# A change to a kernel

A Trainium2 kernel in raw Bass. Each change is traced through the code before it is run; then its result is given, and at the end why.

## The inputs

From the reference program:

~~~python
D_MODEL = 1024
BATCH = 1
SEQ = 512
DEPTH = 1
GRID_W = 64
CTX_LEN = 256
HEAD_DIM = 64
BRANCH_W = 256
N_BRANCH = 4
A_HQ = 4
A_HKV = 2
C_HQ = 4
C_HKV = 2
WINDOW = 128
Q_BLOCK = 128
F_GROUPS = 4
F_GROUP_W = 64
G_HEADS = 4
G_DK = 64
G_DV = 64
G_CHUNK = 32
N_EXPERTS = 16
N_GROUPS = 4
EXPERTS_PER_GROUP = N_EXPERTS // N_GROUPS
TOP_K = 2
D_EXPERT = 256
ROPE_THETA = 10000.0
EPS = 1e-6
MOD_CHUNKS = 6
IN_WIDTHS = (
    A_HQ * HEAD_DIM, A_HKV * HEAD_DIM, A_HKV * HEAD_DIM,
    F_GROUPS * F_GROUP_W,
    C_HQ * HEAD_DIM, C_HKV * HEAD_DIM, C_HKV * HEAD_DIM,
    G_HEADS * G_DK, G_HEADS * G_DK, G_HEADS * G_DK,
    G_HEADS * G_DV, G_HEADS * G_DV,
    N_BRANCH * D_MODEL,
)
IN_SPLITS = tuple(int(v) for v in np.cumsum(IN_WIDTHS)[:-1])
IN_COLS = int(sum(IN_WIDTHS))
kernel_name = 'hybrid_gated_branch_dit_trunk'
_drawn_inputs = setup_inputs
def setup_inputs(seed: int = 0) -> dict:
    key = jax.random.key(seed)
    ks = jax.random.split(key, 24)
    f32 = jnp.float32
    def nrm(k, shape, fan_in, gain=1.0):
        return jax.random.normal(k, shape, f32) * (gain * fan_in ** -0.5)
    def gain_vec(k, shape):
        return 1.0 + 0.05 * jax.random.normal(k, shape, f32)
    return {
        'x': jax.random.normal(ks[0], (BATCH, SEQ, D_MODEL), f32),
        'c': jax.random.normal(ks[1], (BATCH, D_MODEL), f32),
        'ctx': jax.random.normal(ks[2], (BATCH, CTX_LEN, D_MODEL), f32),
        'c_ctx': jax.random.normal(ks[3], (D_MODEL,), f32),
        'mod_w': nrm(ks[4], (DEPTH, D_MODEL, MOD_CHUNKS * D_MODEL), D_MODEL, 0.5),
        'mod_b': 0.01 * jax.random.normal(ks[5], (DEPTH, MOD_CHUNKS * D_MODEL), f32),
        'norm1_g': gain_vec(ks[6], (DEPTH, D_MODEL)),
        'norm2_g': gain_vec(ks[7], (DEPTH, D_MODEL)),
        'w_in': nrm(ks[8], (DEPTH, D_MODEL, IN_COLS), D_MODEL),
        'qnorm_a': gain_vec(ks[9], (DEPTH, HEAD_DIM)),
        'knorm_a': gain_vec(ks[10], (DEPTH, HEAD_DIM)),
        'qnorm_c': gain_vec(ks[11], (DEPTH, HEAD_DIM)),
        'knorm_c': gain_vec(ks[12], (DEPTH, HEAD_DIM)),
        'sink_c': 0.5 * jax.random.normal(ks[13], (DEPTH, C_HQ), f32),
        'hgrn_lb_logits': 0.5 * jax.random.normal(ks[14], (2, DEPTH, G_HEADS * G_DK), f32),
        'hgrn_onorm_g': gain_vec(ks[15], (DEPTH, G_DV)),
        'w_branch': nrm(ks[16], (DEPTH, N_BRANCH, BRANCH_W, D_MODEL), BRANCH_W),
        'w_out': nrm(ks[17], (DEPTH, D_MODEL, D_MODEL), D_MODEL),
        'router_w': nrm(ks[18], (D_MODEL, N_EXPERTS), D_MODEL),
        'router_b': 0.01 * jax.random.normal(ks[19], (N_EXPERTS,), f32),
        'moe_w1': nrm(ks[20], (DEPTH, N_EXPERTS, D_MODEL, D_EXPERT), D_MODEL),
        'moe_w3': nrm(ks[21], (DEPTH, N_EXPERTS, D_MODEL, D_EXPERT), D_MODEL),
        'moe_w2': nrm(ks[22], (DEPTH, N_EXPERTS, D_EXPERT, D_MODEL), D_EXPERT),
    }
def setup_inputs(seed=0):
    import zlib
    import numpy as np
    out = dict(_drawn_inputs(seed))
    spreads = {}
    factors = {'ctx': 3.568,
     'qnorm_a': 7.944,
     'knorm_a': 8.0,
     'qnorm_c': 7.936,
     'knorm_c': 7.038,
     'sink_c': 8.0,
     'hgrn_onorm_g': 4.815}
    for name, (base, spread) in spreads.items():
        noise = np.random.default_rng([zlib.crc32(name.encode()), seed]).standard_normal(out[name].shape)
        drawn = base * np.exp(spread * noise) if base else spread * noise
        out[name] = jnp.asarray(drawn.astype(out[name].dtype))
    for name, factor in factors.items():
        out[name] = (out[name] * factor).astype(out[name].dtype)
    return out
~~~

## The kernel

This version passes the check below. Parts that the changes do not touch are left out, as marked.

~~~python
from contextlib import ExitStack
import numpy as np
import concourse.bass as bass
from concourse import mybir
ALU = mybir.AluOpType
ACT = mybir.ActivationFunctionType
AX = mybir.AxisListType
F32 = mybir.dt.float32
P = 128
D = 1024
KD = D // P
SEQ, CTX = 512, 256
XT, CT = SEQ // P, CTX // P
NT = XT + CT
HD = 64
BW = 256
NB = 4
CH = 32
NCH = P // CH
NE, NG = 16, 4
FE = 256
GATE0 = 2560
EPS = 1e-6
SCALE = HD ** -0.5
NEG = -1e30
CW = 512
RING = 3
GRID_W = 64
TABLE = ["ident", "tri_fw", "tri_bw", "rem_fw", "rem_bw", "win_prev", "win_next", "before", "ones", "iota"]
IND = len(TABLE) * P
LOW = IND + NCH
DFT = LOW + 16
TOK = DFT + 256
EOFF = TOK + 2 * XT
TABW = EOFF + NE
CAP = P
LOADS = ([("mod", c) for c in range(4)]
# ... lines 38 to 40 left out
N_LOADS = len(LOADS)
GATE_ORDER = [3, 1, 0, 2]
def proj_groups():
    out = []
    for n, load in enumerate(LOADS):
        if load[0] != "in":
            continue
        c = load[1]
        if c == 1:
            out += [(n, c, "feat", ft) for ft in range(2)] + [(n, c, "tok", t) for t in range(XT)]
        else:
            out += [(n, c, "tok", t) for t in [4, 5, 0, 1, 2, 3]]
    return out
def gate_steps():
    return [(b, half, j, LOADS.index(("gate", b, half))) for b in GATE_ORDER for half in range(2) for j in range(4)]
def gate_bank(g):
    if 8 <= g <= 16:
        return 6, 1
    return (0 if g % 2 else 6), 2
def fillers():
    out = []
    for g in range(8, 16):
        out += [(g, 0), None, (g, 1), None]
    return out
def attention_units():
    return [(0, h, t) for h in range(4) for t in range(XT)] + [(2, h, t) for h in range(4) for t in range(XT)]
def unit_keys(br, t):
    if br == 0:
        return list(range(NT)), 0
    return [4, 5] + list(range(max(0, t - 1), min(XT - 1, t + 1) + 1)), 256
def build(nc, A, out):
    ctx = ExitStack()
    with ctx:
        def sb(name, shape):
            return ctx.enter_context(nc.sbuf_tensor(name, shape, F32))
        def sem(name):
            return ctx.enter_context(nc.semaphore(name))
# ... lines 78 to 96 left out
        slot_of = ctx.enter_context(nc.sbuf_tensor("slot_of", [P, XT, 2], mybir.dt.int32))
        tokb = ctx.enter_context(nc.sbuf_tensor("tokb", [P, 2 * XT], mybir.dt.bfloat16))
        tok_of = ctx.enter_context(nc.sbuf_tensor("tok_of", [P, NE], mybir.dt.int32))
        extra = ctx.enter_context(nc.sbuf_tensor("extra", [P, 1], mybir.dt.int32))
        xd = nc.dram_tensor("xd", (SEQ, D), F32, kind="Internal").ap()
        ye = nc.dram_tensor("ye", (NE * P, D), F32, kind="Internal").ap()
        arena = sb("arena", [P, 49152])
        def region(at, *shape):
            n = int(np.prod(shape))
            v = arena[:, at:at + n]
            if len(shape) == 1:
                return v
            names = "abcd"[:len(shape)]
            return v.rearrange(f"p ({' '.join(names)}) -> p {' '.join(names)}", **dict(zip(names, shape)))
        SLOT = (KD + 2) * CW
        R_RING, R_HT, R_HC, R1 = 0, 15360, 19456, 21504
        R_YT, R_QK, R_V, R_G = 27648, 31744, 36352, 37888
# ... lines 114 to 125 left out
        H = region(R_G + 6656, 4, 18, HD)
# ... lines 127 to 145 left out
        PT = region(R1 + 1536, 2, 768)
# ... lines 147 to 162 left out
        PICKS = 4
        pick = region(R_HT + 3072, PICKS * XT * P // 2).bitcast(mybir.dt.bfloat16).rearrange("p (a t n) -> p a t n", a=PICKS, t=XT)
        ys = region(R_YT, 2, D)
        sl = region(R_YT + 2048, 2 * P)
# ... lines 167 to 169 left out
        WE = KD * FE
# ... lines 171 to 177 left out
        ps = ctx.enter_context(nc.psum_tensor("ps", [P, 8, 512], F32))
        def const(name):
            i = TABLE.index(name) * P
            return tab[:, i:i + P]
# ... lines 182 to 192 left out
        xT_done, cT_done, hT_x, hT_c = sem("xT_done"), sem("cT_done"), sem("hT_x"), sem("hT_c")
        pj_mm, pj_done, qk_zero = sem("pj_mm"), sem("pj_done"), sem("qk_zero")
        lb_zero, lb_exp, dve_step, act_step, pool_step = sem("lb_zero"), sem("lb_exp"), sem("dve_step"), sem("act_step"), sem("pool_step")
        f_ready, log_ready, cum_done, ex_ready, kq_ready = sem("f_ready"), sem("log_ready"), sem("cum_done"), sem("ex_ready"), sem("kq_ready")
# ... lines 197 to 211 left out
        xs_done, pos_mm, route_ready, slot_step = sem("xs_done"), sem("pos_mm"), sem("route_ready"), sem("slot_step")
        pick_ready, pick_mm, tok_ready, tok_step = sem("pick_ready"), sem("pick_mm"), sem("tok_ready"), sem("tok_step")
        hg_in = [sem(f"hg_in{i}") for i in range(2)]
        ys_out = [sem(f"ys_out{i}") for i in range(2)]
# ... lines 216 to 221 left out
        root_ask, root_done = sem("root_ask"), sem("root_done")
        groups = proj_groups()
        units = attention_units()
        NU = len(units)
        order1 = [4, 5, 0, 1, 2, 3]
        fw_tiles, bw_tiles = [4, 5, 0, 1, 2, 3], [5, 4, 3, 2, 1, 0]
        def last_group(chunk):
            return max(g for g, x in enumerate(groups) if x[1] == chunk) + 1
        def ring_value(n):
            return sum(32 if LOADS[m][0] == "gate" else 16 for m in range(n % RING, n + 1, RING))
        def used_value(n):
            return n // RING + 1
        gates = gate_steps()
        fill = fillers()
        N_OUT = LOADS.index(("out", 0))
        mods_late = [n for n, x in enumerate(LOADS) if x[0] == "mod"][4:]
        def mod_acc(m):
            return (macc if m < 3 else gtmp)[:, m % 2, :]
        def extra_rounds(eng, body):
            eng.wait_ge(route_ready, 1)
            n = eng.value_load(extra[0:1, 0:1], min_val=0, max_val=3)
            with eng.If(n > 0):
                with eng.Fori(1, n + 1) as r:
                    body(r)
        def over_experts(eng, body):
            body(0, 0)
            with eng.Fori(0, NE // 4 - 1) as i:
                for o in range(1, 5):
                    body(i, o)
            for o in range(1, 4):
                body(NE // 4 - 1, o)
        def is_last(i, o):
            return isinstance(i, int) and 4 * i + o == NE - 1
        def nth(r, i, o, period=1):
            return (NE // period) * r + (4 // period) * i + (o // period + 1)
        def state_slot(i):
            return i - 7 if i >= 8 else (17 if i % 2 else 0)
        block = ctx.enter_context(nc.Block())
        @block.sync
        def _(sp):
# ... lines 262 to 278 left out
            def rowview(a):
                return a.rearrange("(k p) -> k p", p=P)
# ... lines 281 to 319 left out
            def load_expert(q, e):
                e = bass.ds(e, 1)
                sp.dma_start(w13[q][:, 0], A["moe_w1"][0, e].rearrange("e (k p) f -> p (e k) f", p=P)).then_inc(moe_in[q], 16)
                sp.dma_start(w13[q][:, 1], A["moe_w3"][0, e].rearrange("e (k p) f -> p (e k) f", p=P)).then_inc(moe_in[q], 16)
                for f in range(2):
                    sp.dma_start(w2[q][f], A["moe_w2"][0, e, f * P:(f + 1) * P].rearrange("e p d -> p (e d)")).then_inc(moe_in[q], 16)
# ... lines 326 to 341 left out
            load_expert(3, 3)
            def weights(r, first=0):
                with sp.Fori(first, NE // 4) as i:
                    for q in range(4):
                        sp.wait_ge(y_mm, NE * r + 4 * i + (q - 3))
                        load_expert(q, 4 * i + q)
            os = out[0].rearrange("(t p) d -> t p d", p=P)
            def store(r):
                for t in range(XT):
                    sp.wait_ge(add_done, 2 * XT * r + 2 * (t + 1))
                    sp.dma_start(os[t], xr[:, t]).then_inc(out_done, 16)
                sp.wait_ge(out_done, 16 * XT * r + 16 * XT)
            def further(r):
                weights(r)
                store(r)
            weights(0, first=1)
            store(0)
            extra_rounds(sp, further)
        @block.tensor
        def _(pe):
            def mm(o, l, r, start, stop):
                return nc.tensor.matmul(o, l, r, start=start, stop=stop, skip_group_check=True)
            def turn(o, i, n=P):
                return nc.tensor.transpose(o, i, ident[0:n, 0:n])
# ... lines 366 to 380 left out
            def mod_sum(m):
                pe.wait_ge(macc_ready, m + 1)
                for j in range(4):
                    last = mm(ps[:, 5, 4 * m + j:4 * m + j + 1], mod_acc(m)[:, j * P:(j + 1) * P], const("ones")[:, 0:1], True, True)
                last.then_inc(macc_mm, 1)
# ... lines 386 to 398 left out
            def proj(g):
                n, c, kind, t = groups[g]
                slot = n % RING
                pe.wait_ge(ring_in[slot], ring_value(n))
                if g >= 2:
                    pe.wait_ge(pj_done, g - 1)
                bank = 6 + g % 2
                lo, hi = {0: (256, 512), 2: (0, 256), 4: (0, 256)}.get(c, (0, 512)) if t >= XT else {1: (256, 512)}.get(c, (0, 512))
# ... lines 407 to 414 left out
                last.then_inc(pj_mm, 1)
                if g + 1 == len(groups) or groups[g + 1][0] != n:
                    pe.wait_ge(pj_mm, g + 1)
                    nc.tensor.sem_inc(ring_used[slot], 1)
# ... lines 419 to 460 left out
            def chunk_att(t):
                if t >= 1:
                    pe.wait_ge(attm_ready, t)
                for d in range(2):
                    for h in range(4):
                        r, pair = (h % 2) * HD, h // 2
                        at = d * 256 + pair * P
                        last = mm(ps[:, h % 2, at:at + P], kinT[t][r:r + HD, 2 * d + pair, :],
                                  qinT[r:r + HD, t, 2 * d + pair, :], True, True)
                last.then_inc(att_done, 1)
            def chunk_out(t):
# ... lines 472 to 489 left out
                last.then_inc(o_done, 1)
            def gate_part(g, part):
                b, half, j, n = gates[g]
                bank, flight = gate_bank(g)
                at = j * P
                if part == 0:
                    pe.wait_ge(ring_in[n % RING], ring_value(n))
                    if g >= flight:
                        pe.wait_ge(th_ready, g - flight + 1)
                for k in range(4 * part, 4 * part + 4):
                    last = mm(ps[:, bank, :], ring[:, n % RING, k, at:at + P], hT[:, k, :], k == 0, k == KD - 1)
                if part == 0:
                    return
                if g >= flight:
                    pe.wait_ge(gm_ready, g - flight + 1)
                for k in range(2):
                    last = mm(ps[:, bank + 1, :], ring[:, n % RING, KD + k, at:at + P], yT[:, b, k, :], k == 0, k == 1)
                last.then_inc(gate_mm, 1)
                if j == 3:
                    pe.wait_ge(gate_mm, g + 1)
                    nc.tensor.sem_inc(ring_used[n % RING], 1)
            def gate(g):
                gate_part(g, 0)
                gate_part(g, 1)
            def turn_y(j, bank):
                y, ft = (yG, yA, yC)[j // 2], j % 2
                for t in range(XT):
                    last = turn(ps[:, bank, t * P:(t + 1) * P], y[:, t, ft * P:(ft + 1) * P])
                last.then_inc(yT_mm, 1)
            pe.wait_ge(hT_x, KD)
            pe.wait_ge(hT_c, KD)
            pe.wait_ge(table_in, 16)
            for g in range(12):
                proj(g)
                if g == 9:
                    mod_sum(0)
            for i in range(NT):
                log_sums(i)
                proj(12 + i)
                turn_qk_in(i)
                if i in (0, 4):
                    mod_sum(1 + i // 4)
            for pos in range(NT):
                proj(18 + pos)
                chunk_kv(pos)
            chunk_att(0)
            for t in range(XT):
                if t < 3:
                    proj(24 + 2 * t)
                    proj(25 + 2 * t)
                chunk_out(t)
                if t + 1 < XT:
                    chunk_att(t + 1)
                if t < 3:
                    mod_sum(3 + t)
            pe.wait_ge(yG_ready, XT)
            for j in range(2):
                turn_y(j, 2 + 2 * j)
            pe.wait_ge(yT_ready, 2)
            for g in range(4):
                gate(g)
            for t in range(XT):
                if t >= 2:
                    pe.wait_ge(gcs_ready, t - 1)
                for ft in range(2):
                    last = mm(ps[:, 2 + 2 * (t % 2), ft * 256:(ft + 1) * 256], fuT[:, ft, t * P:(t + 1) * P],
                              tab[:, DFT:DFT + 256], True, True)
                last.then_inc(fgc_done, 1)
            pe.wait_ge(gcs_ready, XT)
            pe.wait_ge(dft_in, 16)
            for ft in range(2):
                for s in range(XT):
                    for c in range(2):
                        last = mm(ps[:, 2 + 2 * ft, :], gcs[:, s, ft * 256 + c * P:ft * 256 + (c + 1) * P],
                                  dftL[:, c, s, :], s == 0 and c == 0, s == XT - 1 and c == 1)
                last.then_inc(yF_done, 1)
            for g in range(4, 8):
                gate(g)
                if g in (5, 7):
                    mod_sum(6 + g // 7)
            pe.wait_ge(rope_done, XT)
            pe.wait_ge(qk_norm, NT)
            pe.wait_ge(yF_ready, 2)
            pairs = [0, 2, 6, 8, 4, 10]
            for j in range(7):
                if j >= 2:
# ... lines 576 to 583 left out
            def scores(u):
# ... lines 585 to 590 left out
                S = ps[:, 2 * (u % 2):2 * (u % 2) + 2, :].rearrange("p b n -> p (b n)")
# ... lines 592 to 604 left out
            def turn_probs(u):
                br, h, t = units[u]
                tiles, _ = unit_keys(br, t)
                pe.wait_ge(p_ready, u + 1)
                for i in range(len(tiles)):
                    last = turn(ps[:, 2 * (u % 2) + i // 4, (i % 4) * P:(i % 4 + 1) * P], Pr[:, u % 2, i * P:(i + 1) * P])
                last.then_inc(pt_mm, 1)
            def probs_v(u):
                br, h, t = units[u]
                tiles, _ = unit_keys(br, t)
                pe.wait_ge(pt_act, u + 1)
                pe.wait_ge(pt_dve, u + 1)
                if u >= 1:
                    pe.wait_ge(y_norm, u)
                at = (P if br else 0) + (h // 2) * HD
                for i, kt in enumerate(tiles):
                    last = mm(ps[:, 4, 0:HD], PT[:, u % 2, i * P:(i + 1) * P], v[:, kt, at:at + HD],
                              i == 0, i == len(tiles) - 1)
                last.then_inc(pv_done, 1)
            pe.wait_ge(qkT_ready, 7)
# ... lines 625 to 627 left out
            for u in range(NU):
# ... lines 629 to 631 left out
                if u >= 1:
                    probs_v(u - 1)
                if u < len(fill) and fill[u]:
                    gate_part(*fill[u])
            probs_v(NU - 1)
            pe.wait_ge(y_norm, NU)
# ... lines 638 to 651 left out
            def w_out(t):
                for half in range(2):
                    n, m = N_OUT + half, 2 * t + half
                    pe.wait_ge(ring_in[n % RING], ring_value(n))
                    if m >= 2:
                        pe.wait_ge(wo_add, m - 1)
                    for k in range(KD):
                        last = mm(ps[:, m % 2, :], merged[:, k, t * P:(t + 1) * P], ring[:, n % RING, k, :], k == 0, k == KD - 1)
                    last.then_inc(wo_mm, 1)
            def turn_x2(t):
                pe.wait_ge(xn2_done, t + 1)
                if t >= 2:
                    pe.wait_ge(h2T_act, t - 1)
                    pe.wait_ge(h2T_dve, t - 1)
                for k in range(KD):
                    last = turn(ps[:, (2, 6)[t % 2] + k // 4, (k % 4) * P:(k % 4 + 1) * P], xn2[:, t, k * P:(k + 1) * P])
                last.then_inc(x2T_mm, 1)
            def router(t):
                pe.wait_ge(h2T_act, t + 1)
                pe.wait_ge(h2T_dve, t + 1)
                for k in range(KD):
                    last = mm(ps[:, 4, t * NE:(t + 1) * NE], h2T[:, k, t * P:(t + 1) * P], rw[:, k, :], k == 0, k == KD - 1)
                last.then_inc(rt_mm, 1)
# ... lines 675 to 678 left out
            router(0)
            turn_x2(1)
            w_out(3)
            pe.wait_ge(wo_mm, 2 * XT)
            for n in range(N_OUT, N_LOADS):
                nc.tensor.sem_inc(ring_used[n % RING], 1)
            router(1)
            turn_x2(2)
            turn_x2(3)
            router(2)
            router(3)
            pe.wait_ge(gate_ready, 1)
            pe.wait_ge(masks_ready, 1)
            sel = selb.rearrange("p (t e) -> p t e", t=XT)
            for t in range(XT + 1):
                for s_ in range(min(t, XT - 1) + 1):
                    last = mm(ps[:, 5, t * NE:(t + 1) * NE], masks[:, 0 if s_ == t else 1, :], sel[:, s_, :],
                              s_ == 0, s_ == min(t, XT - 1))
            last.then_inc(pos_mm, 1)
            def experts(r):
                if isinstance(r, int):
                    pe.wait_ge(tokb_ready, 1)
                else:
                    pe.wait_ge(aT_ready, NE * r)
                def picks(first, count):
                    for e in range(first, first + count):
                        pe.wait_ge(pick_ready, NE * r + (e + 1))
                        for t in range(XT):
                            last = mm(ps[:, 3, 2 * e:2 * e + 2], pick[:, e % PICKS, t, :], tokb[:, 2 * t:2 * t + 2], t == 0, t == XT - 1)
                        last.then_inc(pick_mm, 1)
                def turn_tokens(i, o):
                    pe.wait_ge(hg_in[o % 2], 16 * nth(r, i, o, 2))
                    for k in range(KD):
                        last = turn(ps[:, k // 4, (k % 4) * P:(k % 4 + 1) * P], hg[:, o % 2, k * P:(k + 1) * P])
                    last.then_inc(hg_mm, 1)
                def outputs(i, o):
                    pe.wait_ge(aT_ready, nth(r, i, o))
                    pe.wait_ge(ys_done, nth(r, i, o))
                    for half in range(2):
                        for f in range(2):
                            last = mm(ps[:, 4 + 2 * (o % 2) + half, :], aT[:, f, :], w2[o % 4][f][:, half * 512:(half + 1) * 512],
                                      f == 0, f == 1)
                    last.then_inc(y_mm, 1)
                def step(i, o):
                    pe.wait_ge(moe_in[o % 4], 64 * nth(r, i, o, 4))
                    pe.wait_ge(hgT_act, nth(r, i, o))
                    pe.wait_ge(hgT_dve, nth(r, i, o))
                    for k in range(KD):
                        last = mm(ps[:, 2, :].rearrange("p (w f) -> p w f", w=2), hgT[:, k, :], w13[o % 4][:, :, k, :],
                                  k == 0, k == KD - 1)
                    last.then_inc(h_mm, 1)
                    if not is_last(i, o):
                        turn_tokens(i, o + 1)
                    if o >= 1:
                        outputs(i, o - 1)
                    pe.wait_ge(a_done, nth(r, i, o))
                    if o == 0:
                        pe.wait_ge(tok_ready, 4 * r + 4)
                    for f in range(2):
                        last = turn(ps[:, 3, f * P:(f + 1) * P], a_tok[:, f * P:(f + 1) * P])
                    last.then_inc(a_mm, 1)
                picks(0, 12)
                turn_tokens(0, 0)
                picks(12, 4)
                over_experts(pe, step)
                outputs(NE // 4 - 1, 3)
            experts(0)
            extra_rounds(pe, experts)
        @block.scalar
        def _(act):
            A_ = nc.scalar.activation
            act.wait_ge(cols_ready, 1)
            A_(econd[:, :], cols[:, 0:16], ACT.Exp, scale=-1.0).then_inc(econd_ready, 1)
            for t in range(NT):
                act.wait_ge(x_in[t], 16)
                A_(gf[:, 0:2, :].rearrange("p a b -> p (a b)"), xin[:, t], ACT.Square,
                   accum_out=stat[:, t:t + 1]).then_inc(ssq_done, 1)
                act.wait_ge(ssq_done, t + 1)
            for n in range(4):
                act.wait_ge(mrow_mm, n + 1)
                A_(mrow[0:2, n, :], ps[0:2, 4 + n, :], ACT.Copy).then_inc(mrow_ready, 1)
            act.wait_ge(a1_ready, 1)
            for k in range(KD):
                act.wait_ge(xT_done, k + 1)
                A_(hT[:, k, :], ps[:, 2 + k % 2, :], ACT.Identity, bias=modc[:, k, 0:1], scale=A1[:, k, 0:1]).then_inc(hT_x, 1)
            act.wait_ge(lb_zero, 1)
            A_(omlb, omlb, ACT.Exp).then_inc(lb_exp, 1)
            def copy(o, i):
                return A_(o, i, ACT.Copy)
            def take(g):
                n, c, kind, t = groups[g]
                act.wait_ge(pj_mm, g + 1)
                B = ps[:, 6 + g % 2, :]
                heads = lambda a, b: B[:, a:b].rearrange("p (h e) -> p h e", e=HD)
                def queries(first):
                    return copy(qk[:, t, first:first + 4, :].rearrange("p (a b) e -> p b a e", a=2),
                                B[:, 0:256].rearrange("p (b a e) -> p b a e", b=2, a=2))
                if c == 3:
# ... lines 777 to 799 left out
                else:
                    last = queries(6)
                last.then_inc(pj_done, 1)
            def log_f(i):
                act.wait_ge(f_ready, i + 1)
                if i >= 1:
                    act.wait_ge(cum_done, i)
                A_(hlog, hf, ACT.Ln).then_inc(log_ready, 1)
            def exp_sums(i):
                t = order1[i]
                act.wait_ge(cum_done, i + 1)
                if i >= 1:
                    act.wait_ge(kq_ready, i)
                if t >= 1 and t < XT:
                    act.wait_ge(qkinT_done, t)
                A_(hrem, ps[:, 0, :], ACT.Exp)
# ... lines 816 to 836 left out
            def take_y(j, bank):
                act.wait_ge(yT_mm, j + 1)
                copy(yT[:, (3, 0, 2)[j // 2], j % 2, :], ps[:, bank, :]).then_inc(yT_ready, 1)
            def tanh(g):
                act.wait_ge(gate_mm, g + 1)
                if g >= 2:
                    act.wait_ge(gm_ready, g - 1)
                A_(th[:, g % 2, :], ps[:, gate_bank(g)[0], :], ACT.Tanh, scale=0.5).then_inc(th_ready, 1)
# ... lines 845 to 856 left out
            for j in range(7):
                act.wait_ge(qkT_mm, j + 1)
                B = ps[:, 2 + j % 2, :]
# ... lines 860 to 866 left out
            def pt_copy(u):
                act.wait_ge(pt_mm, u + 1)
                if u >= 2:
                    act.wait_ge(pv_done, u - 1)
                copy(PT[:, u % 2, 0:512], ps[:, 2 * (u % 2), :]).then_inc(pt_act, 1)
            def filler_tanh(u):
                if 0 <= u < len(fill) and fill[u] and fill[u][1] == 1:
                    tanh(fill[u][0])
            for u, (br, h, t) in enumerate(units):
                tiles, lo = unit_keys(br, t)
                w = len(tiles) * P
                S = ps[:, 2 * (u % 2):2 * (u % 2) + 2, :].rearrange("p b n -> p (b n)")
                b3 = 8 + 4 * (u % 4)
# ... lines 880 to 901 left out
            def modulate_x2(t):
                act.wait_ge(x2T_mm, t + 1)
                for k in range(KD // 2):
                    last = A_(h2T[:, k, t * P:(t + 1) * P], ps[:, (2, 6)[t % 2], k * P:(k + 1) * P], ACT.Identity,
                              bias=modc[:, 3 * KD + k, 0:1], scale=A2[:, k:k + 1])
                last.then_inc(h2T_act, 1)
# ... lines 908 to 917 left out
            def experts(r):
                if not isinstance(r, int):
                    act.wait_ge(add_done, 2 * XT * r)
                def modulate(i, o):
                    act.wait_ge(hg_mm, nth(r, i, o))
                    for k in range(KD // 2):
                        last = A_(hgT[:, k, :], ps[:, 0, k * P:(k + 1) * P], ACT.Identity,
                                  bias=modc[:, 3 * KD + k, 0:1], scale=A2[:, k:k + 1])
                    last.then_inc(hgT_act, 1)
                def store(i, o):
                    act.wait_ge(ys_done, nth(r, i, o) + 2)
                    act.dma_start(ye[bass.ds(P * (4 * i + o), P), :], ys[:, o % 2]).then_inc(ys_out[o % 2], 16)
                def step(i, o):
                    act.wait_ge(h_mm, nth(r, i, o))
                    A_(sl, ps[:, 2, 0:256], ACT.Silu).then_inc(silu_ready, 1)
                    if not is_last(i, o):
                        modulate(i, o + 1)
                    act.wait_ge(a_mm, nth(r, i, o))
                    copy(aT.rearrange("p f n -> p (f n)"), ps[:, 3, 0:256]).then_inc(aT_ready, 1)
                    if o >= 1:
                        store(i, o - 1)
                modulate(0, 0)
                over_experts(act, step)
                store(NE // 4 - 1, 3)
# ... lines 942 to 944 left out
        def _(dve):
            V = nc.vector
            steps = [0]
            def link(ins):
                steps[0] += 1
                ins.then_inc(dve_step, 1)
                dve.wait_ge(dve_step, steps[0])
            roots = [0]
            def rsqrt(o, i, inv):
                V.tensor_scalar(o, i, inv, EPS, ALU.mult, ALU.add).then_inc(root_ask, 1)
                roots[0] += 1
                dve.wait_ge(root_done, roots[0])
# ... lines 957 to 987 left out
            def sigmoid(e):
                link(V.tensor_scalar(e, e, 1.0, None, ALU.add))
                link(V.reciprocal(e, e))
            for i, t in enumerate(order1):
                dve.wait_ge(pj_done, i + 1)
                sigmoid(gf[:, t, :])
            def silu_of(x, t, group):
                dve.wait_ge(pj_done, group + 1)
                sigmoid(egate[:, t])
                link(V.tensor_tensor(x[:, t], x[:, t], egate[:, t], ALU.mult))
            def forget(i):
                t = order1[i]
                if i >= 1:
                    dve.wait_ge(log_ready, i)
                link(V.tensor_tensor(hf, gf[:, t, :], omlb, ALU.mult))
                V.tensor_tensor(hf, hf, lb, ALU.add).then_inc(f_ready, 1)
                dve.wait_ge(f_ready, i + 1)
                link(V.tensor_scalar(hk[:, i % 2], hf, -1.0, 1.0, ALU.mult, ALU.add))
# ... lines 1006 to 1045 left out
            def mod_partial(m):
# ... lines 1047 to 1057 left out
                V.sem_inc(ring_used[slot], 1)
            dve.wait_ge(pj_done, 20)
            for t in range(XT):
                dve.wait_ge(att_done, t + 1)
# ... lines 1062 to 1072 left out
                link(V.tensor_tensor(osq, osb, osb, ALU.mult))
                link(V.tensor_reduce(stat[:, 24:28], osq, AX.X, ALU.add))
                rsqrt(stat[:, 24:28], stat[:, 24:28], 1.0 / HD)
                link(V.tensor_tensor(osb, osb, stat[:, 24:28].unsqueeze(2).broadcast_to([P, 4, HD]), ALU.mult))
                link(V.tensor_tensor(osb, osb, onorm[:, :].unsqueeze(1).broadcast_to([P, 4, HD]), ALU.mult))
                V.tensor_tensor(yG[:, t], osb.rearrange("p a e -> p (a e)"), gg[:, t], ALU.mult).then_inc(yG_ready, 1)
            def gated(g):
                b, half, j, n = gates[g]
                dve.wait_ge(th_ready, g + 1)
                if g >= 10:
                    dve.wait_ge(merged_add, g - 9)
                V.scalar_tensor_tensor(merged[:, half * 4 + j, :] if g < 8 else gtmp[:, g % 2, :], th[:, g % 2, :], 1.0,
                                       ps[:, gate_bank(g)[0] + 1, :], ALU.add, ALU.mult).then_inc(gm_ready, 1)
            dve.wait_ge(yG_ready, XT)
            for t in range(8):
                if t < NT:
                    X = qk[:, t]
                    sq = nsq.rearrange("p (h e) -> p h e", e=HD)
                    link(V.tensor_tensor(sq, X, X, ALU.mult))
                    link(V.tensor_reduce(stat[:, 40:52], sq, AX.X, ALU.add))
                    rsqrt(stat[:, 40:52], stat[:, 40:52], 1.0 / HD)
                    link(V.tensor_tensor(X, X, stat[:, 40:52].unsqueeze(2).broadcast_to([P, 12, HD]), ALU.mult))
# ... lines 1095 to 1098 left out
            def pt_copy(u):
                br, h, t = units[u]
                w = len(unit_keys(br, t)[0]) * P
                dve.wait_ge(pt_mm, u + 1)
                if u >= 2:
                    dve.wait_ge(pv_done, u - 1)
                if w > 512:
                    V.tensor_copy(PT[:, u % 2, 512:w], ps[:, 2 * (u % 2) + 1, 0:w - 512]).then_inc(pt_dve, 1)
                else:
                    V.sem_inc(pt_dve, 1)
            def normalise(u):
                br, h, t = units[u]
                b3 = 8 + 4 * (u % 4)
                dve.wait_ge(p_ready, u + 1)
                if br:
                    link(V.tensor_tensor(stat[:, b3 + 1:b3 + 2], stat[:, b3 + 1:b3 + 2], stat[:, b3 + 2:b3 + 3], ALU.add))
                link(V.reciprocal(stat[:, b3 + 3:b3 + 4], stat[:, b3 + 1:b3 + 2]))
                dve.wait_ge(pv_done, u + 1)
                V.tensor_scalar((yC if br else yA)[:, t, h * HD:(h + 1) * HD], ps[:, 4, 0:HD],
                                stat[:, b3 + 3:b3 + 4], None, ALU.mult).then_inc(y_norm, 1)
            def filler_gated(u):
                if 0 <= u < len(fill) and fill[u] and fill[u][1] == 1:
                    gated(fill[u][0])
            for u, (br, h, t) in enumerate(units):
                tiles, lo = unit_keys(br, t)
                w = len(tiles) * P
                S = ps[:, 2 * (u % 2):2 * (u % 2) + 2, :].rearrange("p b n -> p (b n)")
                b3 = 8 + 4 * (u % 4)
                dve.wait_ge(sc_done, u + 1)
                link(V.tensor_reduce(stat[:, b3:b3 + 1], S[:, lo:lo + w], AX.X, ALU.max))
                if br:
                    link(V.tensor_scalar(stat[:, b3:b3 + 1], stat[:, b3:b3 + 1], SCALE, sink[:, h:h + 1], ALU.mult, ALU.max))
# ... lines 1131 to 1154 left out
            def residual(m):
                t, half = m // 2, m % 2
                dve.wait_ge(wo_mm, m + 1)
                cut = slice(half * 512, (half + 1) * 512)
                if m >= 2:
                    dve.wait_ge(wo_add, m - 1)
                link(V.tensor_tensor(gtmp[:, m % 2, :], ps[:, m % 2, :], m2bc[:, cut], ALU.mult))
                V.tensor_tensor(xr[:, t, cut], xr[:, t, cut], gtmp[:, m % 2, :], ALU.add).then_inc(wo_add, 1)
            def modulate_x2(t):
                dve.wait_ge(x2T_mm, t + 1)
                for k in range(KD // 2, KD):
                    last = V.tensor_scalar(h2T[:, k, t * P:(t + 1) * P], ps[:, (3, 7)[t % 2], (k - 4) * P:(k - 3) * P],
                                           A2[:, k:k + 1], modc[:, 3 * KD + k, 0:1], ALU.mult, ALU.add)
                last.then_inc(h2T_dve, 1)
# ... lines 1169 to 1177 left out
            def rank(o, x, n, work):
                g, eqm = (rt[:, work + a * 256:work + a * 256 + n * 16].rearrange("p (n e j) -> p n e j", e=4, j=4) for a in range(2))
                xj = x.unsqueeze(2).broadcast_to([P, n, 4, 4])
                xe = x.unsqueeze(3).broadcast_to([P, n, 4, 4])
                low = tab[:, LOW:LOW + 16].rearrange("p (e j) -> p e j", e=4).unsqueeze(1).broadcast_to([P, n, 4, 4])
                V.tensor_tensor(g, xj, xe, ALU.is_gt)
                link(V.tensor_tensor(eqm, xj, xe, ALU.is_equal))
                link(V.tensor_tensor(eqm, eqm, low, ALU.mult))
                link(V.tensor_tensor(g, g, eqm, ALU.add))
                link(V.tensor_reduce(o, g, AX.X, ALU.add))
            dve.wait_ge(rt_exp, 1)
            sc, bi, sel = rt[:, 0:64], rt[:, 64:128], rt[:, 128:192]
# ... lines 1190 to 1197 left out
            gs, gr = rt[:, 192:208], rt[:, 208:224]
            link(V.tensor_reduce(gs, g16(bi), AX.X, ALU.add))
            rank(g16(gr), g16(gs), 4, 512)
            link(V.tensor_scalar(gr, gr, 0.5, None, ALU.is_lt))
            link(V.tensor_tensor(g16(sel), g16(sel), gr.unsqueeze(2).broadcast_to([P, 16, 4]), ALU.mult))
            V.tensor_copy(selb, sel).then_inc(gate_ready, 1)
            link(V.tensor_tensor(sc, sc, sel, ALU.mult))
            link(V.tensor_reduce(rt[:, 224:228], sc.rearrange("p (t e) -> p t e", t=XT), AX.X, ALU.add))
            link(V.reciprocal(rt[:, 228:232], rt[:, 224:228]))
            link(V.tensor_tensor(gate[:, :, :], sc.rearrange("p (t e) -> p t e", t=XT),
# ... lines 1208 to 1218 left out
            def token_places():
                eoff = tab[:, EOFF:EOFF + NE].unsqueeze(1).broadcast_to([P, XT, NE])
                link(V.tensor_scalar(tE(sv), eoff, 1.0, None, ALU.add))
                link(V.tensor_tensor(sv, sv, sel, ALU.mult))
                link(V.tensor_reduce(hi, tE(sv), AX.X, ALU.max))
                link(V.tensor_tensor(tE(eqm), tE(sv), over_e(hi), ALU.is_equal))
                for to, val in ((place, tE(before)), (base, eoff), (wt, gate[:, :, :])):
                    link(V.tensor_tensor(tE(eqs), tE(eqm), val, ALU.mult))
                    link(V.tensor_reduce(to[:, :, 1], tE(eqs), AX.X, ALU.add))
                    link(V.tensor_tensor(tE(eqs), tE(sel), val, ALU.mult))
                    link(V.tensor_reduce(to[:, :, 0], tE(eqs), AX.X, ALU.add))
                    link(V.tensor_tensor(to[:, :, 0], to[:, :, 0], to[:, :, 1], ALU.subtract))
                link(V.tensor_reduce(nmax[:, 0:1], total, AX.X, ALU.max))
                for m in range(1, 4):
                    link(V.tensor_scalar(nmax[:, m:m + 1], nmax[:, 0:1], CAP * m + 0.5, None, ALU.is_gt))
                link(V.tensor_reduce(nmax[:, 0:1], nmax[:, 1:4], AX.X, ALU.add))
                V.tensor_copy(extra[:, :], nmax[:, 0:1]).then_inc(route_ready, 1)
            dve.wait_ge(xs_done, 16 * XT)
            V.sem_inc(ys_done, 2)
            V.sem_inc(ys_out[0], 16)
            V.sem_inc(ys_out[1], 16)
            tok_sum = rt[:, 600:604]
            V.tensor_copy(tokb[:, :], tab[:, TOK:TOK + 2 * XT]).then_inc(tokb_ready, 1)
            def experts(r):
                if not isinstance(r, int):
                    for par in range(2):
                        dve.wait_ge(hg_in[par], 16 * (NE // 2 * r))
                    dve.wait_ge(add_done, 2 * XT * r)
                    V.tensor_scalar(posm, posm, -float(CAP), None, ALU.add).then_inc(shift_done, 1)
                    V.tensor_scalar(place, place, -float(CAP), None, ALU.add).then_inc(shift_done, 1)
                    dve.wait_ge(shift_done, 2 * r)
                def picks(first, count):
                    for e in range(first, first + count):
                        if e >= PICKS or not isinstance(r, int):
                            dve.wait_ge(pick_mm, NE * r + (e + 1 - PICKS))
                        V.tensor_tensor(pick[:, e % PICKS], const("iota").unsqueeze(1).broadcast_to([P, XT, P]),
                                        tE(posm)[:, :, e:e + 1].broadcast_to([P, XT, P]), ALU.is_equal).then_inc(pick_ready, 1)
                        if e % 4 == 3:
                            dve.wait_ge(pick_mm, NE * r + (e + 1))
                            V.tensor_reduce(tok_sum, ps[:, 3, 2 * (e - 3):2 * (e + 1)].rearrange("p (e c) -> p e c", c=2),
                                            AX.X, ALU.add).then_inc(tok_step, 1)
                            dve.wait_ge(tok_step, 4 * r + (e // 4 + 1))
                            V.tensor_copy(tok_of[:, e - 3:e + 1], tok_sum).then_inc(tok_ready, 1)
                            dve.wait_ge(tok_ready, 4 * r + (e // 4 + 1))
                def token_rows():
                    if isinstance(r, int):
                        token_places()
                    V.tensor_scalar(cut_, place, 0.0, CAP - 1.0, ALU.max, ALU.min).then_inc(slot_step, 1)
                    dve.wait_ge(slot_step, 4 * r + 1)
                    V.tensor_tensor(win, cut_, place, ALU.is_equal).then_inc(slot_step, 1)
                    dve.wait_ge(slot_step, 4 * r + 2)
                    V.tensor_tensor(win, win, wt, ALU.mult).then_inc(slot_step, 1)
                    V.tensor_tensor(slot_of[:, :, :], cut_, base, ALU.add).then_inc(slot_step, 1)
                def modulate(i, o):
                    dve.wait_ge(hg_mm, nth(r, i, o))
                    for k in range(KD // 2, KD):
                        last = V.tensor_scalar(hgT[:, k, :], ps[:, 1, (k - 4) * P:(k - 3) * P], A2[:, k:k + 1],
                                               modc[:, 3 * KD + k, 0:1], ALU.mult, ALU.add)
                    last.then_inc(hgT_dve, 1)
                def scale_outputs(i, o):
                    dve.wait_ge(y_mm, nth(r, i, o))
                    dve.wait_ge(ys_out[o % 2], 16 * nth(r, i, o, 2))
                    bank = 4 + 2 * (o % 2)
                    V.tensor_tensor(ys[:, o % 2], ps[:, bank:bank + 2, :].rearrange("p b n -> p (b n)"), m5bc,
                                    ALU.mult).then_inc(ys_done, 1)
                def step(i, o):
                    dve.wait_ge(silu_ready, nth(r, i, o))
                    V.tensor_tensor(a_tok, sl, ps[:, 2, 256:512], ALU.mult).then_inc(a_done, 1)
                    if not is_last(i, o):
                        modulate(i, o + 1)
                    if o >= 1:
                        scale_outputs(i, o - 1)
                    else:
                        token_rows()
                picks(0, 12)
                modulate(0, 0)
                picks(12, 4)
                over_experts(dve, step)
                scale_outputs(NE // 4 - 1, 3)
                dve.wait_ge(slot_step, 4 * r + 4)
                if not isinstance(r, int):
                    dve.wait_ge(out_done, 16 * XT * r)
                for t in range(XT):
                    dve.wait_ge(yg_in[t], 32 * r + 32)
                    for c in range(2):
                        V.scalar_tensor_tensor(xr[:, t], yg[t][:, c], win[:, t, c:c + 1], xr[:, t], ALU.mult, ALU.add).then_inc(add_done, 1)
                        dve.wait_ge(add_done, 2 * XT * r + 2 * t + c + 1)
            experts(0)
            extra_rounds(dve, experts)
        @block.gpsimd
        def _(pool):
            G = nc.gpsimd
            steps = [0]
            def link(ins):
                steps[0] += 1
                ins.then_inc(pool_step, 1)
                pool.wait_ge(pool_step, steps[0])
            roots = [0]
            def root(o):
                roots[0] += 1
                pool.wait_ge(root_ask, roots[0])
                G.tensor_tensor(o, o, mhalf[:, 0:o.shape[1]], ALU.pow).then_inc(root_done, 1)
            link(G.memset(mhalf[:, :], -0.5))
# ... lines 1322 to 1343 left out
            pool.wait_ge(qkinT_done, XT)
            pool.wait_ge(pj_done, last_group(4))
            for s in range(2 * NT):
                t = (fw_tiles, bw_tiles)[s % 2][s // 2]
# ... lines 1348 to 1379 left out
            G.tensor_copy(masks[:, 0], const("before"))
            G.tensor_copy(masks[:, 1], const("ones")).then_inc(masks_ready, 1)
            pool.wait_ge(xs_done, 16 * XT)
            def experts(r):
                for e in range(NE):
                    pool.wait_ge(tok_ready, 4 * r + (e // 4 + 1))
                    if e >= 2 or not isinstance(r, int):
                        pool.wait_ge(hg_mm, NE * r + (e - 1))
                    G.sem_inc(gather_go, 1)
                    G.indirect_dma_start(hg[:, e % 2], None, xd, bass.IndirectOffsetOnAxis(ap=tok_of[:, e:e + 1], axis=0))\
                        .then_inc(hg_in[e % 2], 16)
                for par in range(2):
                    pool.wait_ge(ys_out[par], 16 * (NE // 2) * r + 16 * (NE // 2 + 1))
                pool.wait_ge(hg_mm, NE * r + NE)
                if not isinstance(r, int):
                    pool.wait_ge(add_done, 2 * XT * r)
                pool.wait_ge(slot_step, 4 * r + 4)
                G.sem_inc(gather_go, 1)
                for t in range(XT):
                    for c in range(2):
                        G.indirect_dma_start(yg[t][:, c], None, ye, bass.IndirectOffsetOnAxis(ap=slot_of[:, t, c:c + 1], axis=0))\
                            .then_inc(yg_in[t], 16)
            experts(0)
            extra_rounds(pool, experts)
_INS = ['x', 'c', 'ctx', 'c_ctx', 'mod_w', 'mod_b', 'norm1_g', 'norm2_g', 'w_in', 'qnorm_a', 'knorm_a', 'qnorm_c',
# ... lines 1405 to 1439 left out
def kernel(**inputs):
# ... lines 1441 to 1448 left out
    for key, a in arrays.items():
        args[key[3:]] = nc.dram_tensor(key, a.shape, mybir.dt.from_np(a.dtype), kind="ExternalInput").ap()
    out = nc.dram_tensor("out_0", (1, SEQ, D), F32, kind="ExternalOutput").ap()
# ... lines 1452 to 1455 left out
~~~

## The check

Each version is built for the chip and then run in the instruction-level simulator with its race detector on. The run must end, and the outputs must be finite and agree with the reference within bounds. A version can fail by a data race, a semaphore race, a deadlock, NaN or inf, wrong values, a read of memory that it has not written, or a refusal by the build. The simulator fills memory that was never written with NaN and refuses most reads of bytes that still belong to an earlier tile.

## Change 1, to the kernel above

~~~diff
--- before.py
+++ after.py
@@ -542,11 +542,14 @@
                     chunk_att(t + 1)
                 if t < 3:
                     mod_sum(3 + t)
+            pe.wait_ge(pj_done, len(groups))
+            gate_part(0, 0)
             pe.wait_ge(yG_ready, XT)
             for j in range(2):
                 turn_y(j, 2 + 2 * j)
             pe.wait_ge(yT_ready, 2)
-            for g in range(4):
+            gate_part(0, 1)
+            for g in range(1, 4):
                 gate(g)
             for t in range(XT):
                 if t >= 2:
@@ -702,9 +705,12 @@
                     pe.wait_ge(aT_ready, NE * r)
                 def picks(first, count):
                     for e in range(first, first + count):
+                        f = e // 4
+                        if e % 4 == 0 and f >= 2:
+                            pe.wait_ge(tok_ready, 4 * r + (f - 1))
                         pe.wait_ge(pick_ready, NE * r + (e + 1))
                         for t in range(XT):
-                            last = mm(ps[:, 3, 2 * e:2 * e + 2], pick[:, e % PICKS, t, :], tokb[:, 2 * t:2 * t + 2], t == 0, t == XT - 1)
+                            last = mm(ps[:, 3 + 4 * (f % 2), 2 * e:2 * e + 2], pick[:, e % PICKS, t, :], tokb[:, 2 * t:2 * t + 2], t == 0, t == XT - 1)
                         last.then_inc(pick_mm, 1)
                 def turn_tokens(i, o):
                     pe.wait_ge(hg_in[o % 2], 16 * nth(r, i, o, 2))
@@ -727,6 +733,8 @@
                         last = mm(ps[:, 2, :].rearrange("p (w f) -> p w f", w=2), hgT[:, k, :], w13[o % 4][:, :, k, :],
                                   k == 0, k == KD - 1)
                     last.then_inc(h_mm, 1)
+                    if o == 0:
+                        picks(12, 4)
                     if not is_last(i, o):
                         turn_tokens(i, o + 1)
                     if o >= 1:
@@ -737,9 +745,9 @@
                     for f in range(2):
                         last = turn(ps[:, 3, f * P:(f + 1) * P], a_tok[:, f * P:(f + 1) * P])
                     last.then_inc(a_mm, 1)
-                picks(0, 12)
+                picks(0, 8)
                 turn_tokens(0, 0)
-                picks(12, 4)
+                picks(8, 4)
                 over_experts(pe, step)
                 outputs(NE // 4 - 1, 3)
             experts(0)
@@ -1247,19 +1255,19 @@
                     V.tensor_scalar(posm, posm, -float(CAP), None, ALU.add).then_inc(shift_done, 1)
                     V.tensor_scalar(place, place, -float(CAP), None, ALU.add).then_inc(shift_done, 1)
                     dve.wait_ge(shift_done, 2 * r)
-                def picks(first, count):
+                def make_picks(first, count):
                     for e in range(first, first + count):
                         if e >= PICKS or not isinstance(r, int):
                             dve.wait_ge(pick_mm, NE * r + (e + 1 - PICKS))
                         V.tensor_tensor(pick[:, e % PICKS], const("iota").unsqueeze(1).broadcast_to([P, XT, P]),
                                         tE(posm)[:, :, e:e + 1].broadcast_to([P, XT, P]), ALU.is_equal).then_inc(pick_ready, 1)
-                        if e % 4 == 3:
-                            dve.wait_ge(pick_mm, NE * r + (e + 1))
-                            V.tensor_reduce(tok_sum, ps[:, 3, 2 * (e - 3):2 * (e + 1)].rearrange("p (e c) -> p e c", c=2),
-                                            AX.X, ALU.add).then_inc(tok_step, 1)
-                            dve.wait_ge(tok_step, 4 * r + (e // 4 + 1))
-                            V.tensor_copy(tok_of[:, e - 3:e + 1], tok_sum).then_inc(tok_ready, 1)
-                            dve.wait_ge(tok_ready, 4 * r + (e // 4 + 1))
+                def take_tokens(f):
+                    dve.wait_ge(pick_mm, NE * r + 4 * (f + 1))
+                    V.tensor_reduce(tok_sum, ps[:, 3 + 4 * (f % 2), 8 * f:8 * f + 8].rearrange("p (e c) -> p e c", c=2),
+                                    AX.X, ALU.add).then_inc(tok_step, 1)
+                    dve.wait_ge(tok_step, 4 * r + (f + 1))
+                    V.tensor_copy(tok_of[:, 4 * f:4 * f + 4], tok_sum).then_inc(tok_ready, 1)
+                    dve.wait_ge(tok_ready, 4 * r + (f + 1))
                 def token_rows():
                     if isinstance(r, int):
                         token_places()
@@ -1289,10 +1297,16 @@
                     if o >= 1:
                         scale_outputs(i, o - 1)
                     else:
+                        take_tokens(3)
                         token_rows()
-                picks(0, 12)
+                make_picks(0, 5)
+                take_tokens(0)
+                make_picks(5, 4)
+                take_tokens(1)
+                make_picks(9, 3)
                 modulate(0, 0)
-                picks(12, 4)
+                take_tokens(2)
+                make_picks(12, 4)
                 over_experts(dve, step)
                 scale_outputs(NE // 4 - 1, 3)
                 dve.wait_ge(slot_step, 4 * r + 4)
~~~

### Trace

1. The diff, hunk by hunk.
   - PE, after the `chunk_out` loop: adds a wait on `pj_done` for `len(groups)`, then `gate_part(0, 0)` (bank 6, ring slot of gate 0). `gate_part(0, 1)` (bank 7) follows `yT_ready`, then gates 1 to 3.
   - PE `picks`: `f = e // 4`, bank 3 or 7 by `f % 2`, new `tok_ready` wait for f >= 2.
   - PE `step`: `picks(12, 4)` when `o == 0`, after `h_mm`.
   - PE prologue: `picks(0, 8)`, `turn_tokens(0, 0)`, `picks(8, 4)`.
   - DVE: `picks` is split into `make_picks` (buffer `pick`, `pick_ready`) and `take_tokens(f)` (`tok_sum`, `tok_of`, `tok_step`, `tok_ready`).
   - DVE: `take_tokens(3)` moves before `token_rows()` in step 0, and the prologue is reordered.

2. Is `pj_done` of 30 reachable, and does it free bank 6? Chunk 1 gives 2+4 groups and the four others 6 each, so 30. PE issues 12+6+6+6 = 30. `take` increments once per group on ACT. Could a `take` stand after `take_y` in ACT's program, which would now deadlock? The ACT order is partly left out. The old `gate(0)` wrote banks 6 and 7 with no `pj_done` wait of its own, so it relied on the takes of groups 28 and 29 coming before `yT_ready` or `yG_ready`. Both would break if those takes followed `take_y`: `yT_ready` comes from `take_y`, and `yG_ready` comes before any need for it. The printed lines therefore point to takes first.

3. Can the earlier wait on `ring_in[n % RING]` block? The load needs `ring_used` of its slot, from PE's own earlier work (the first `mod` loads and the `proj` groups, all issued) and from Pool's `mod_partial`. The part of `mod_partial` up to m = 5 precedes PE's `mod_sum(5)`. A later one would run on DVE, and the printed DVE lines between `yG_ready` and `gated` need no `yT_mm` or `yT_ready`. The only work now delayed behind this load is `turn_y`, and its consumer is ACT `take_y`. SP's own order is left out; no printed line makes a gate load wait on `turn_y`.

4. Is the split accumulation of gate 0 kept whole? Part 0 runs k = 0..3 in bank 6 with start at k = 0; part 1 runs k = 4..7. Between them PE writes `turn_y(0, 2)` and `turn_y(1, 4)`, banks 2 and 4. The Trainium skill's PSUM page says that a first matmul or transpose clears bits only in its own bank. Bank 6 is untouched, so k = 4 adds. `gate_mm` still rises once, and `range(1, 4)` covers the remaining gates. Part 1 writes bank 7, also covered by the 30 takes.

5. Do `picks` and `take_tokens` address the same columns? PE writes columns 2e, 2e+1; family f spans 8f to 8f+7. DVE reads `8 * f:8 * f + 8` in bank `3 + 4 * (f % 2)`. f=0: bank 3, 0..7. f=1: bank 7, 8..15. f=2: bank 3, 16..23. f=3: bank 7, 24..31. `tok_of` gets 4f..4f+3. They match.

6. Can PE write a bank while DVE reads it? `take_tokens(0)` reads bank 3 after `pick_mm` 4; PE then writes e=4..7 in bank 7. At e=8 PE waits `tok_ready` 1, which follows the bank 3 read. `take_tokens(1)` reads bank 7; PE's e=12 waits `tok_ready` 2. `take_tokens(2)` reads bank 3; the next bank 3 writer is the `a_tok` transpose, which waits for `4 * r + 4`. `take_tokens(3)` reads bank 7; its next writer is `outputs(0, 1)` in the step with o=2, after that same wait. Each pair is closed.

7. Who held bank 7 before f=1 in round 0? `turn_x2(3)` wrote banks 6 and 7; `modulate_x2` read bank 7 and raised `h2T_dve`. `router(3)` waits `h2T_dve` 4 and `h2T_act` 4 on PE before any pick. Router uses bank 4 and positions bank 5. Free.

8. Who held bank 7 in a further round? `outputs(3, 3)` writes banks 6 and 7 for expert 15, and DVE `scale_outputs` reads them. PE's e=4 waits `pick_ready` at 16r+5. That increment comes from a `make_picks` that DVE issues after it, and DVE has waited on its own final `add_done`, whose gathers need `ys_out` of the last stores, which need `ys_done`. The read is finished. Bank 3 at e=0 is guarded by `aT_ready` of 16r, against ACT's copy.

9. Is there a deadlock in the prologue, r=0?
   - DVE `make_picks(0, 5)`: e=4 waits `pick_mm` 1; `pick_ready` becomes 5. `take_tokens(0)` waits `pick_mm` 4, which PE reaches with `pick_ready` 4. `tok_ready` = 1.
   - `make_picks(5, 4)`: e=5..8 wait `pick_mm` 2..5. PE can do e=4 at `pick_ready` 5, so 5 is reachable. `take_tokens(1)` waits 8: PE's e=5..7 have `pick_ready` 6..8. `tok_ready` = 2.
   - `make_picks(9, 3)` waits 6, 7, 8: met. `pick_ready` = 12.
   - `modulate(0, 0)` waits `hg_mm` 1. PE finished `picks(0, 8)` and waits `hg_in[0]` 16; Pool's e=0 needs only `tok_ready` 1. Met.
   - `take_tokens(2)` waits 12: PE `picks(8, 4)` needs `tok_ready` 1 and `pick_ready` 9..12. Met.
   - `make_picks(12, 4)` waits 9..12: met. `pick_ready` = 16.

10. Step (0, 0). PE: `moe_in`, `hgT_act` 1, `hgT_dve` 1, matmuls in bank 2, `h_mm` 1. `picks(12, 4)` needs `tok_ready` 2 and `pick_ready` 13..16, all raised before DVE's step. Then `turn_tokens(0, 1)` needs `hg_in[1]` 16, for which Pool's e=1 needs `tok_ready` 1. DVE: `a_done` 1, `modulate(0, 1)` on `hg_mm` 2, `take_tokens(3)` on `pick_mm` 16, `tok_ready` 4. PE then passes `a_done` 1 and `tok_ready` 4. ACT awaits `hg_mm` 2, then `a_mm` 1. No cycle. Pool's experts 12 to 15 need `tok_ready` 4 as well as `hg_mm` from 11 on, so they are not starved.

11. Does `picks(12, 4)` run more than once? `over_experts` passes o=0 only in `body(0, 0)`; the loop passes 1..4 and the tail 1..3. At o=4 the test `o == 0` is false. DVE's `else` branch of `if o >= 1` has the same single trip. `pick_mm` gains exactly 16 per round, and `NE * r + 4 * (f + 1)` agrees with it.

12. Are the shared SBUF buffers safe? `pick[:, e % 4]` is rewritten only after `pick_mm` e-3, in round r after 16r+e-3. `tok_sum` is rewritten only after the previous `tok_ready`, and `tok_step` separates the reduce from the copy. In further rounds `tok_of` is guarded by the DVE waits on `hg_in`, unchanged. `pick` now lives until PE ends step (0, 0)'s picks, while DVE writes `a_tok`. `pick` occupies arena 18432..19455 and `sl` 29696..29951. The addresses of `a_tok` and `hgT` are left out; `hgT` was already written between the old picks. No printed line shows an overlap.

13. Operands: PE output goes to PSUM, [P, 2] float32 in one bank; DVE has one PSUM input and an SBUF output. The new names are all defined inside `experts`. Legal.

14. Weighing: no fault follows from the printed lines. The riskiest new access is the f=3 matmul into bank 7 during step (0, 0), closed by `pe.wait_ge(tok_ready, 4 * r + (f - 1))` before it and the `4 * r + 4` wait after it. The remaining doubt is hidden placement of `a_tok` and the hidden SP and ACT order around gate 0. The forecast is a pass.

Verdict before the run: it passes the check (chance of passing: 87 in 100).

### Result

The version passed the check.

## Why change 1 passed

A near version failed with a data race:

~~~text
PsumBankConflict: PSUM bank conflict (core 0): PE WRITE(ps) and the earlier DVE READ(ps) both use PSUM bank 3, partitions 0-31, and nothing orders them: the earlier instruction is DVE instruction #604 and engine PE is only synchronized with DVE instructions through #603.
Prior Instruction I-5603 : DVE TensorReduce wait:S[pick_mm]>=4 out=[dt.float32@arena_set+20056:[[49152, 128], [1, 4]]] in=[dt.float32@ps_set+1536:[[4096, 128], [2, 4], [1, 2]]] op=AluOpType.add axis=AxisListType.X  update:S[tok_step]++1
[cut]
~~~

From that version to this one:

~~~diff
--- before.py
+++ after.py
@@ -706,7 +706,10 @@
                 def picks(first, count):
                     for e in range(first, first + count):
+                        f = e // 4
+                        if e % 4 == 0 and f >= 2:
+                            pe.wait_ge(tok_ready, 4 * r + (f - 1))
                         pe.wait_ge(pick_ready, NE * r + (e + 1))
                         for t in range(XT):
-                            last = mm(ps[:, 3, 2 * e:2 * e + 2], pick[:, e % PICKS, t, :], tokb[:, 2 * t:2 * t + 2], t == 0, t == XT - 1)
+                            last = mm(ps[:, 3 + 4 * (f % 2), 2 * e:2 * e + 2], pick[:, e % PICKS, t, :], tokb[:, 2 * t:2 * t + 2], t == 0, t == XT - 1)
                         last.then_inc(pick_mm, 1)
                 def turn_tokens(i, o):
@@ -1261,5 +1264,5 @@
                 def take_tokens(f):
                     dve.wait_ge(pick_mm, NE * r + 4 * (f + 1))
-                    V.tensor_reduce(tok_sum, ps[:, 3, 8 * f:8 * f + 8].rearrange("p (e c) -> p e c", c=2),
+                    V.tensor_reduce(tok_sum, ps[:, 3 + 4 * (f % 2), 8 * f:8 * f + 8].rearrange("p (e c) -> p e c", c=2),
                                     AX.X, ALU.add).then_inc(tok_step, 1)
                     dve.wait_ge(tok_step, 4 * r + (f + 1))
~~~

The easiest place to break was the token pick pipeline. DVE now issues `make_picks(0, 5)` before `take_tokens(0)`, so `pick_ready` already stands at 5 while DVE reduces columns 0..7. PE can therefore run expert 4's matmuls during that reduce; the old `if e % 4 == 3` block held back pick 4 until its `tok_ready` wait had passed.

In the near version both used bank 3. Its message names the DVE `TensorReduce` with `wait:S[pick_mm]>=4`, input `ps_set+1536` (3 × 512, bank 3), against a PE write to bank 3 that nothing orders. The message does not print the PE instruction; expert 4's matmul is the likely one. Disjoint columns do not help: the PSUM page of the Trainium skill says two engines in one bank and quadrant collide, whatever the address.

The bank change keeps this version right. `ps[:, 3 + 4 * (f % 2), ...]` puts family 1 in bank 7 while family 0 is read in bank 3. `pe.wait_ge(tok_ready, 4 * r + (f - 1))` at e=8 and e=12 holds PE until the reduce of family f-2 in the same bank is done, since `tok_ready` rises on the copy issued after the `tok_step` wait. It restates an order that already holds: `pick_ready` for e=8 comes from a `make_picks` that DVE issues after `take_tokens(0)` has waited on `tok_ready`, and that for e=12 comes after `take_tokens(1)`.

On a chip. No chip run of this version is shown, and a pass in the simulator leaves that open.

The trace in hindsight. The forecast was right. Step 6 decided it: the banks alternate, and e=8 and e=12 come after `tok_ready` 1 and 2. Step 9 shows why this matters, with `pick_ready` reaching 5 before `take_tokens(0)`. Its claim that bank 7's "next writer is `outputs(0, 1)` in the step with o=2" stands on recount: `outputs(i, o - 1)` with o=1 writes banks 4 and 5, and with o=2 it writes banks 6 and 7. Steps 2 and 3 rested on left-out `take`, `load` and ACT order, and step 12 on unprinted addresses; the pass settles these for the simulator only.

To carry over. When a change lets a producer run ahead of a PSUM reader on another engine, check by bank and quadrant, not by column, that each write into the bank waits for the last read of it.
